# A change to a kernel

A Trainium2 kernel in raw Bass. Each change is traced through the code before it is run; then its result is given, and at the end why.

## The inputs

From the reference program:

~~~python
D_MODEL = 1024
BATCH = 1
SEQ = 1024
DEPTH = 1
DEC_BATCH = 8
DEC_SEQ = 4
PAST_LEN = 512
PAGE_SIZE = 128
N_META = 16
MIX_WIDTH = D_MODEL
POOL_WIDTH = MIX_WIDTH // 2
POOL_WINDOWS = (2, 4, 8, 16)
POOL_GROUP = POOL_WIDTH // len(POOL_WINDOWS)
POOL_HIST = max(POOL_WINDOWS) - 1
ATTN_WIDTH = MIX_WIDTH - POOL_WIDTH
HEAD_DIM = 64
N_HEADS = ATTN_WIDTH // HEAD_DIM
SB_BLOCK = 128
SB_BIAS_HI = -2.0
SB_BIAS_LO = -9.0
N_GROUPS = 4
EXPERTS_PER_GROUP = 8
N_EXPERTS = N_GROUPS * EXPERTS_PER_GROUP
TOP_K = 2
D_EXPERT = D_MODEL // 2
MOE_BLOCK = 64
EPS = 1e-6
kernel_name = 'hymba_pool_stickbreak_hmoe_step'
_drawn_inputs = setup_inputs
def setup_inputs(seed: int = 0) -> dict:
    key = jax.random.key(seed)
    ks = jax.random.split(key, 24)
    f32 = jnp.float32
    n_pages = PAST_LEN // PAGE_SIZE
    n_used = DEC_BATCH * n_pages
    n_phys = n_used + n_used // 4
    nrm = lambda k, shape, s: jax.random.normal(k, shape, f32) * s
    page_table = jax.random.permutation(ks[5], n_phys)[:n_used].reshape(DEC_BATCH, n_pages).astype(jnp.int32)
    sb_bias = jnp.broadcast_to(jnp.linspace(SB_BIAS_HI, SB_BIAS_LO, N_HEADS, dtype=f32), (DEPTH, N_HEADS)) + nrm(ks[20], (DEPTH, N_HEADS), 0.05)
    return {
        'x_prompt': nrm(ks[0], (BATCH, SEQ, D_MODEL), 1.0),
        'x_sample': nrm(ks[1], (DEC_BATCH, DEC_SEQ, D_MODEL), 1.0),
        'cache_k': nrm(ks[2], (DEPTH, n_phys, PAGE_SIZE, N_HEADS, HEAD_DIM), 1.0),
        'cache_v': nrm(ks[3], (DEPTH, n_phys, PAGE_SIZE, N_HEADS, HEAD_DIM), 1.0),
        'state_pool': nrm(ks[4], (DEPTH, DEC_BATCH, POOL_HIST, POOL_WIDTH), 1.0),
        'page_table': page_table,
        'meta_tokens': nrm(ks[6], (N_META, D_MODEL), 1.0),
        'norm_mix': 1.0 + nrm(ks[7], (DEPTH, D_MODEL), 0.02),
        'w_in': nrm(ks[8], (DEPTH, D_MODEL, POOL_WIDTH + 3 * ATTN_WIDTH), D_MODEL ** -0.5),
        'g_q': 1.0 + nrm(ks[9], (DEPTH, HEAD_DIM), 0.02),
        'g_k': 1.0 + nrm(ks[10], (DEPTH, HEAD_DIM), 0.02),
        'sb_bias': sb_bias,
        'w_pool': nrm(ks[11], (DEPTH, len(POOL_WINDOWS), POOL_GROUP, POOL_GROUP), POOL_GROUP ** -0.5),
        'pool_scale': 1.0 + nrm(ks[12], (DEPTH, POOL_WIDTH), 0.02),
        'w_out': nrm(ks[13], (DEPTH, MIX_WIDTH, D_MODEL), MIX_WIDTH ** -0.5),
        'norm_ffn': 1.0 + nrm(ks[14], (DEPTH, D_MODEL), 0.02),
        'w_group': nrm(ks[15], (DEPTH, D_MODEL, N_GROUPS), D_MODEL ** -0.5),
        'w_expert': nrm(ks[16], (DEPTH, D_MODEL, N_EXPERTS), D_MODEL ** -0.5),
        'w_gate': nrm(ks[17], (DEPTH, N_EXPERTS, D_MODEL, D_EXPERT), D_MODEL ** -0.5),
        'w_up': nrm(ks[18], (DEPTH, N_EXPERTS, D_MODEL, D_EXPERT), D_MODEL ** -0.5),
        'w_down': nrm(ks[19], (DEPTH, N_EXPERTS, D_EXPERT, D_MODEL), D_EXPERT ** -0.5),
    }
def setup_inputs(seed=0):
    import zlib
    import numpy as np
    out = dict(_drawn_inputs(seed))
    spreads = {}
    factors = {'g_q': 23.775, 'pool_scale': 2.938, 'norm_ffn': 3.341}
    for name, (base, spread) in spreads.items():
        noise = np.random.default_rng([zlib.crc32(name.encode()), seed]).standard_normal(out[name].shape)
        drawn = base * np.exp(spread * noise) if base else spread * noise
        out[name] = __import__('jax').numpy.asarray(drawn.astype(out[name].dtype))
    for name, factor in factors.items():
        out[name] = (out[name] * factor).astype(out[name].dtype)
    return out
~~~

## The kernel

This version passes the check below. Parts that the changes do not touch are left out, as marked.

~~~python
import math
import concourse.bass as bass
from concourse import mybir
F32 = mybir.dt.float32
F32R = mybir.dt.float32r
I32 = mybir.dt.int32
U32 = mybir.dt.uint32
ACT = mybir.ActivationFunctionType
ALU = mybir.AluOpType
AXX = mybir.AxisListType.X
P = 128
D = 1024
KT = D // P
SEQ, META = 1024, 16
TP = SEQ + META
DB, DS = 8, 4
# ... lines 17 to 20 left out
LAST = NT - 1
TAILP = TP - P * LAST
H, HD = 8, 64
HP = H // 2
PW = 512
AW = H * HD
# ... lines 27 to 29 left out
PAST, PAGE = 512, 128
NPG = PAST // PAGE
EPS = 1e-6
CG = 256
NK = TP
SQ = 4
# ... lines 36 to 68 left out
def hybrid_step(nc, x_prompt, x_sample, cache_k, cache_v, state_pool, page_table, meta_tokens,
# ... lines 70 to 74 left out
    def place(name, shape, dtype, at):
        size = 4
        for n in shape[1:]:
            size *= n
        size = -(-size // 32) * 32
        assert base <= at and at + size <= end, (name, at, size, end)
        return nc.alloc_sbuf_tensor_at(name, shape, dtype, offset=at), at + size
    at_x = base
    xh, at = place("xh", [P, KT, T], F32R, at_x)
    xl, at_w = place("xl", [P, KT, T], F32R, at)
    w_raw, w_hi, w_lo = [], [], []
    at = at_w
    for i in range(2):
        for lst, nm, dt in ((w_raw, "w_raw", F32), (w_hi, "w_hi", F32R), (w_lo, "w_lo", F32R)):
            tns, at = place(f"{nm}{i}", [P, KT, CG], dt, at)
            lst.append(tns)
    at_q = at
    cat, at = place("cat", [P, LAST, 2, KT, P], F32R, at_x)
    cat_tail, at = place("cat_tail", [P, 2, KT, ROWS[-1]], F32R, at)
# ... lines 94 to 100 left out
    vv, at_m = place("vv", [P, NT, AW], F32, at)
    xt = []
    at = at_m
# ... lines 104 to 109 left out
    for i in range(2):
        tns, at = place(f"sq{i}", [P, CG], F32, at)
        sq.append(tns)
    for i in range(NKN):
        tns, at = place(f"kn{i}", [P, CG], F32, at)
# ... lines 115 to 133 left out
    smp_mask, at = place("smp_mask", [P, DB // SQ, ROWS[-1]], F32, at)
# ... lines 135 to 140 left out
    pt_sb, at = place("pt_sb", [1, DB * NPG], I32, at)
    at_u = at
    u_ext, at = place("u_ext", [P, NG, 16 + TP], F32, at_m)
    es, at = place("es", [P, NG, DB, 20], F32, at)
    d_tail, at = place("d_tail", [P, NG, ROWS[-1]], F32, at)
    wsmall = []
    for i in range(2):
        tns, at = place(f"wsmall{i}", [P, DB, 20], F32, at)
        wsmall.append(tns)
    assert at <= at_c
    wsum, at = [], at_u
    for i in range(2):
        tns, at = place(f"wsum{i}", [P, 16 + TP], F32, at)
        wsum.append(tns)
    NVS = 4
    v_up = [place(f"v_up{i}", [P, AW], F32, at_u + 4 * AW * i)[0] for i in range(NVS)]
    unseen, at = place("unseen", [P, NK], F32, at_w)
    qz, at = place("qz", [P, HP, DB, 32], F32, at)
    dv_tail, at = place("dv_tail", [TAILP, AW], F32, at)
    o_sb, at = place("o_sb", [P, AW], F32, at)
    NARROW = 4 * P
    keep, qT_sum, at_keep, at_sum = [], [], [], []
    for i in range(2):
        at_keep.append(at)
        tns, at = place(f"keep{i}", [P, 2 * NK], F32, at)
        keep.append(tns)
    for i in range(2):
        at_sum.append(at)
        tns, at = place(f"qsum{i}", [P, 2, NT, P], F32, at)
        qT_sum.append(tns)
    assert at <= at_q, (at, at_q)
    smp_keep, at = place("smp_keep", [P, NKS + 1], F32, at_keep[0] + 8 * NARROW)
    assert at <= at_keep[1]
    smp_w, at = place("smp_w", [P, NKS], F32, at_keep[1] + 8 * NARROW)
    assert at <= at_sum[0]
    smp_wT, at = place("smp_wT", [P, NPG + 1, P], F32, at_sum[0] + 4 * NARROW)
    assert at <= at_sum[1]
    slot = 4 * PAGE * SQ * NPG
    at_k = [at_u, at_m + 512]
    pgk = [place(f"pgk{i}", [PAGE, SQ, NPG, P], F32, at_k[i])[0] for i in range(2)]
    pgv = [place("pgv0", [PAGE, SQ, AW], F32, at_m + 512 + slot)[0], vv[:, NPG:NPG + SQ, :]]
    assert at_m + 512 + 2 * slot <= at_m + 4 * NG * (16 + TP) and NARROW == P * NPG
    kTs = [x[:, :, NARROW:NARROW + PAST] for x in (qT, kT)]
    w_r, at = place("w_r", [P, KT, NGRP + NE], F32, at_u + 4 * D)
    lg, at_b = place("lg", [P, NT, NGRP + NE], F32, at)
    xmid, at_e = place("xmid", [P, NT, D], F32, at_q)
# ... lines 187 to 196 stand in the diff
            tns, at = place(f"{nm}{n}", [P, KT, OCOLS[n][1]], F32R, at)
            lst.append(tns)
    assert at <= at_q
    assert at_m + 512 + 2 * w_part <= at_c and at_e + 2 * w_part <= at_m + 512
    size = 4 * KT * F
    at_cat, at_wo, at_xm = [[at + size * j for j in range(n)] for at, n in ((at_x, 4), (at_w, 3), (at_q, 3))]
    at_ring = [at_cat[0], at_cat[1], at_xm[0], at_cat[2], at_xm[1]] + at_wo + [at_cat[3], at_xm[2]]
    NWS = len(at_ring)
    w_ring = [place(f"w_ring{n}", [P, KT, F], F32, at)[0] for n, at in enumerate(at_ring)]
    assert 3 * size == 6 * 8 * KT * P
    assert at_w + 3 * size <= at_q and at_q + 3 * size <= at_e + size
    xg, xeT, yo = [], [], []
    at = at_e + size
    for i in range(2):
        tns, at = place(f"xg{i}", [P, D], F32, at)
        xg.append(tns)
    at_x2 = at
    for i in range(2):
        tns, at = place(f"xeT{i}", [P, KT, CAP], F32, at)
        xeT.append(tns)
    at_a = at
    assert at_a + 6400 <= at_ss
    at = at_c
    for i in range(2):
        tns, at = place(f"yo{i}", [CAP, D], F32, at)
        yo.append(tns)
    zrow, _ = place("zrow", [CAP, D], F32, at_c)
    hT, at = place("hT", [P, FT, CAP], F32, at_u)
    sgl, at = place("sgl", [CAP, F], F32, at)
    hid, at = place("hid", [CAP, F], F32, at)
    gffn, at = place("gffn", [P, D], F32, at_u)
    nT = [place(f"nT{i}", [P, KT, P], F32, at_e + 4 * D * i)[0] for i in range(2)]
    junk2, at = place("junk2", [P, D], F32, at_e + 8 * D)
    assert at <= at_e + size
    def table(at, limit, shapes):
        found = []
        for nm, shape, dt in shapes:
            tns, at = place(nm, shape, dt, at)
            found.append(tns)
        assert at <= limit, (at, limit)
        return found
# ... lines 238 to 240 left out
    (before, ones, io_row, io4, io8, jt, tok, prow, gmx, goh, gex, gw, oh, mx, gt, rk, tr, rsum, eb, bsum) = table(at_a, at_ss, (
        ("before", [P, P], F32), ("ones", [P, P], F32), ("io_row", [P, P], F32), ("io4", [P, NGRP], F32),
        ("io8", [P, EPG], F32), ("jt", [P, OVMAX], F32), ("tok", [P, NT], F32), ("prow", [P, 1], F32), ("gmx", [P, NT], F32),
        ("goh", [P, NT, NGRP], F32), ("gex", [P, NT, NGRP], F32), ("gw", [P, NT], F32), ("oh", [P, 2, NT, EPG], F32),
        ("mx", [P, 2, NT], F32), ("gt", [P, 2, NT], F32), ("rk", [P, 2, NT], F32), ("tr", [P, 2, NT], F32),
        ("rsum", [P, NT], F32), ("eb", [P, NT, NE], F32), ("bsum", [P, NT, NE], F32)))
# ... lines 247 to 259 left out
    def proj_ps(s):
        return bank[:, 2 + s % 4, 0:CG]
# ... lines 262 to 301 left out
    NSG = DB // SQ
    NKEY = NSG * HP
# ... lines 304 to 306 left out
    def smp_turn(g):
        return key_turn(HP * g + HP - 1) + 2
    TURNED, SUMMED, SUMMED_2, O_TURNED = 2, 3, 5, 6
# ... lines 310 to 318 left out
    for i in range(NU + 2):
        for k in range(NKEY):
            if i == key_turn(k):
                ring += [(("keys", k, j), "act" if j % 2 == 0 else "dve") for j in range(SQ)]
        for g in range(NSG):
            if i == smp_turn(g) + TURNED:
                ring += [(("weights", g, j), "act") for j in range(2)]
            if i == smp_turn(g) + O_TURNED:
# ... lines 327 to 333 left out
    def turned(*what):
        return ring_at[what] + 1
    def copied(*what):
        return freed_by(ring_at[what])[1]
    def smp_out(part, g, rows):
        lo = TAILP + SQ * DS * g
        return cat_tail[rows, part, HP:KT, lo:lo + SQ * DS].rearrange("p c (b j) -> p b c j", j=DS)
    SMP_STEP = P - 2 * DS
    def smp_in(n, half, rows):
        v = bank[rows, 4 + n % 2, 0:HP * SMP_STEP].rearrange("p (c n) -> p c n", n=SMP_STEP)
        wide = bank[rows, 4 + n % 2, :].rearrange("p (c b e) -> p b c e", c=HP, e=32)
        return wide[:, 0:SQ, :, DS * half:DS * half + DS]
# ... lines 346 to 399 left out
    s_t = sem("banks_transposed")
# ... lines 401 to 404 left out
    s_avs = sem("sample_values_summed")
# ... lines 406 to 412 left out
    s_wold = [sem(f"w_out_loaded{n}") for n in range(NO)]
    s_woh = sem("w_out_hi_ready")
    s_wol = sem("w_out_lo_ready")
# ... lines 416 to 420 left out
    s_zr = sem("zero_rows_ready")
# ... lines 422 to 459 left out
    s_pool = sem("pool_chain")
# ... lines 461 to 482 left out
    def tile_done(t):
        return wsteps.index((NO - 1, t)) + 1
# ... lines 485 to 501 left out
    k_scr = nc.dram_tensor("k_scr", [DB, NPG, PAGE, AW], F32).ap()
    v_scr = nc.dram_tensor("v_scr", [DB, NPG, PAGE, AW], F32).ap()
# ... lines 504 to 538 left out
    def weights_of(b, i, j):
        w = w_ring[slot_of(b, i, j)][:, :, :]
        return w if j < 2 else w.rearrange("p (f a) n -> p f (a n)", a=KT // FT)
# ... lines 542 to 565 left out
    with nc.allow_non_contiguous_dma(reason="small vectors and broadcasts"), blk as block:
        @block.sync
        def _(sp):
# ... lines 569 to 581 left out
            def load_w(n):
                kind, half = order[n]
                c = first_col[kind] + half * CG
# ... lines 585 to 587 left out
                sp.dma_start(w_raw[n % 2][:, :, :], w_in_v[:, :, c:c + CG]).then_inc(s_wld[n % 2], 16)
            def copy_page(n):
                src, dst = ((cache_k, k_scr), (cache_v, v_scr))[n // (DB * NPG)]
                b, j = n // NPG % DB, n % NPG
                page = sp.value_load(pt_sb[0:1, b * NPG + j:b * NPG + j + 1], min_val=0, max_val=cache_k.shape[0] - 1)
# ... lines 593 to 615 left out
            for s in range(NS):
# ... lines 617 to 626 left out
                if kind == "v":
                    sp.wait_ge(s_v, s + 1)
                    sp.dma_start(v_all[row0(t):row0(t) + r, half * CG:half * CG + CG],
                                 vv[0:r, t, half * CG:half * CG + CG]).then_inc(s_vst, 16)
                elif kind == "k":
                    m = s - NV
                    sp.wait_ge(s_kn, m + 1)
                    sp.dma_start(k_all[row0(t):row0(t) + r, half * CG:half * CG + CG],
# ... lines 635 to 648 left out
                if s >= NV:
                    while pages < min(2 * DB * NPG, 2 * (s - NV + 1)):
# ... lines 651 to 656 left out
            sp.wait_ge(s_cp, 16 * 2 * DB * NPG)
            def load_keys(k):
                g, hp = k // HP, k % HP
                if k >= 2:
                    sp.wait_ge(s_t, turned("keys", k - 2, SQ - 1))
                for b in range(SQ):
                    src = k_scr[SQ * g + b].rearrange("j p f -> p j f")[:, :, P * hp:P * hp + P]
                    sp.dma_start(pgk[k % 2][:, b, :, :], src).then_inc(s_kld[k % 2], 16)
            def load_values(n):
                g, c = n // NPG, n % NPG
                if n >= 2:
                    sp.wait_ge(s_avs, SQ * (n - 1))
                src = v_scr[SQ * g:SQ * g + SQ, c].rearrange("b p f -> p b f")
                sp.dma_start(pgv[n % 2][:, :, :], src).then_inc(s_vld[n % 2], 16)
            sp.wait_ge(s_uscr, 16)
            sp.dma_start(pool_s[:, HIST - DS:HIST, :],
                         u_scr.rearrange("(b s) w -> b s w", s=DS)).then_inc(s_ust, 16)
            sp.wait_ge(s_d, NG)
            load_keys(0)
            sp.wait_ge(s_pm, NUS)
            load_keys(1)
            load_values(0)
            for k in range(2, 4):
                load_keys(k)
            sp.wait_ge(s_ava, NARROW_FROM)
            sp.wait_ge(s_avb, NARROW_FROM)
            load_values(1)
            for k in range(4, NKEY):
                load_keys(k)
            sp.wait_ge(s_t, turned("keys", NKEY - 1, SQ - 1))
            for n in range(2, NPG):
                load_values(n)
            def load_w_out(n):
                lo, cols = OCOLS[n]
                sp.dma_start(wo_raw[n][:, :, :], w_out_v[:, :, lo:lo + cols]).then_inc(s_wold[n], 16)
            sp.wait_ge(s_cst2, 16 * NCONST)
            sp.wait_ge(s_ust, 48)
            load_w_out(0)
            for n in range(NPG, NSG * NPG):
                load_values(n)
            sp.wait_ge(s_ava, NU)
            sp.wait_ge(s_avb, NU)
            load_w_out(1)
            for t in tiles:
                lo = P * t - META
                if t == 0:
                    sp.dma_start(xmid[0:META, 0, :], meta_tokens).then_inc(s_xr[t], 16)
                    sp.dma_start(xmid[META:P, 0, :], x_prompt[0, 0:P - META, :]).then_inc(s_xr[t], 16)
                elif t < LAST:
                    sp.dma_start(xmid[:, t, :], x_prompt[0, lo:lo + P, :]).then_inc(s_xr[t], 32)
                else:
                    sp.dma_start(xmid[0:TAILP, t, :], x_prompt[0, lo:SEQ, :]).then_inc(s_xr[t], 16)
# ... lines 709 to 715 stand in the diff
            sp.dma_start(w_r[:, :, 0:NGRP], w_group.rearrange("(p kt) e -> p kt e", p=P)).then_inc(s_wr, 16)
            sp.dma_start(w_r[:, :, NGRP:NGRP + NE], w_expert.rearrange("(p kt) e -> p kt e", p=P)).then_inc(s_wr, 16)
            def load_half(j, e, b, i, half):
                part = (gate_v, up_v, down_v)[j][slice(e, e + 1) if type(e) is int else bass.ds(e, 1)].rearrange("a p k f -> (a p) k f")
                dst = weights_of(b, i, j)
                h = dst.shape[1] // 2
                k = slice(h * half, h * half + h)
                sp.dma_start(dst[:, k, :], part[:, k, :]).then_inc(s_wl[slot_of(b, i, j)][half], 16)
            def load_part(q):
                b, j = parts[q]
                for half in range(2):
                    free_part(q, half)
                    load_half(j, b, b, b % 2, half)
            def free_part(q, half):
                if q >= NWS:
                    b, j = parts[q - NWS]
                    sp.wait_ge(s_dp if j == 2 else s_gp, used(b, half))
            def load_pair(q):
                for half in range(2):
                    for p in (q, q + 1):
                        b, j = parts[p]
                        free_part(p, half)
                        load_half(j, b, b, b % 2, half)
            def load_further(e, b, i):
                sp.wait_ge(s_gp, 8 * b - 8)
                for half in range(2):
                    for j in range(2):
                        load_half(j, e, b, i, half)
                sp.wait_ge(s_dp, 8 * b - 8)
                for half in range(2):
                    load_half(2, e, b, i, half)
            sp.wait_ge(s_zr, 2)
            sp.dma_start(n_scr[T:NY, :], zrow[:, :]).then_inc(s_yst, 16)
            sp.dma_start(y_all[T:NY, :], zrow[:, :]).then_inc(s_yst, 16)
            for t in range(NT):
                r = ROWS[t]
                if t == LAST:
                    sp.wait_ge(s_wo, len(wsteps))
                    load_part(5)
                sp.wait_ge(s_n2, t + 1)
                sp.dma_start(n_scr[row0(t):row0(t) + r, :], xg[t % 2][0:r, :]).then_inc(s_nst[t % 2], 16)
# ... lines 757 to 792 left out
        def _(pool):
# ... lines 794 to 818 left out
            pool.wait_ge(s_xT, NT)
            for i in range(NKN):
                pool.wait_ge(s_kst[i], 16 * len([m for m in range(2 * NT) if m % NKN == i]))
            chain.link(pool.memset(u_ext[:, :, 0:16], 0.0))
            pool.memset(es[:, :, :, 0:1], 0.0).then_inc(s_pad, 1)
            pool.wait_ge(s_pr, ends[6])
            pool.wait_ge(s_wlo, 7)
            chain.link(pool.memset(unseen[:, :], 0.0))
            pool.affine_select(out=unseen[:, NK - P:NK], in_=unseen[:, NK - P:NK], compare_op=ALU.is_gt, fill=1.0,
                               base=0, pattern=[[-1, P]], channel_multiplier=1).then_inc(s_unseen, 1)
            pool.memset(qz[:, :, :, :], 0.0).then_inc(s_pad, 1)
            v_step(LAST)
            pool.wait_ge(s_dv, NT)
            pool.wait_ge(s_mask, 2)
            def diff(g):
                w = WINDOWS[g]
                pool.wait_ge(s_uc, u_copies(3 * g + 2))
                pool.wait_ge(s_ut, g + 1)
                src, n = u_ext[:, g, :], 1
                srcs = es[:, g, :, :]
                k = 0
                while n < w:
                    dst, dsts = wsum[k % 2], wsmall[k % 2]
                    chain.done(pool.tensor_tensor(dst[:, 2 * n - 1:16 + TP], src[:, 2 * n - 1:16 + TP],
                                                  src[:, n - 1:16 + TP - n], ALU.add))
                    chain.done(pool.tensor_tensor(dsts[:, :, 2 * n - 1 + 1:20], srcs[:, :, 2 * n - 1 + 1:20],
                                                  srcs[:, :, n:20 - n], ALU.add))
                    chain.settle()
                    src, srcs, n, k = dst, dsts, 2 * n, k + 1
                u, lo = u_ext[:, g, 16:16 + TP], PIECES[2][0]
                sums = src[:, 16:16 + TP]
                tail = d_tail[:, g, TAILP:TAILP + TS].rearrange("p (b j) -> p b j", j=DS)
                chain.done(pool.tensor_tensor(sums[:, 0:w - 1], sums[:, 0:w - 1], rcnt[:, 0:w - 1], ALU.mult))
                chain.done(pool.tensor_scalar(sums[:, w - 1:TP], sums[:, w - 1:TP], 1.0 / w, None, ALU.mult))
                chain.done(pool.tensor_scalar(tail, srcs[:, :, 16:20], 1.0 / w, None, ALU.mult))
                chain.settle()
                chain.done(pool.tensor_tensor(d_tail[:, g, 0:TAILP], sums[:, lo:TP], u[:, lo:TP], ALU.subtract))
                chain.done(pool.tensor_tensor(tail, tail, es[:, g, :, 16:20], ALU.subtract))
                chain.settle()
                pool.tensor_tensor(u[:, 0:lo], sums[:, 0:lo], u[:, 0:lo], ALU.subtract).then_inc(s_d, 1)
                pool.wait_ge(s_d, g + 1)
            for g in range(NG):
                diff(g)
            pool.wait_ge(s_wo, NT)
            pool.memset(lg[:, LAST, :], 0.0).then_inc(s_zr, 1)
            pool.memset(zrow[:, :], 0.0).then_inc(s_zr, 1)
            pool.wait_ge(s_zr, 2)
            chain.link(pool.memset(ones[:, :], 1.0))
            chain.link(pool.memset(before[:, :], 1.0))
            chain.link(pool.affine_select(out=before[:, :], in_=before[:, :], compare_op=ALU.is_gt, fill=0.0,
                                          base=0, pattern=[[1, P]], channel_multiplier=-1))
            for out, pattern, first, mult in ((tok[:, :], [[P, NT]], -T, 1), (io4[:, :], [[1, NGRP]], -NGRP, 0),
                                              (io8[:, :], [[1, EPG]], -EPG, 0), (io_row[:, :], [[1, P]], 0, 0),
                                              (jt[:, :], [[CAP, OVMAX]], CAP, 0)):
                chain.link(pool.iota(out, pattern, base=first, channel_multiplier=mult,
                                     allow_small_or_imprecise_dtypes=True))
            pool.iota(prow[:, :], [[0, 1]], base=T, channel_multiplier=1,
                      allow_small_or_imprecise_dtypes=True).then_inc(s_tbl, 1)
            def rows_named(b, further):
                return (tab[:, b:b + 1] if b < NE else further[b % 2][:, 0:1]).bitcast(U32)
            def gather(b):
                i = b % 2
                pool.wait_ge(s_ix, 1 if b < NE else b - NE + 2)
                if b >= 2:
                    pool.wait_ge(s_xt, b - 1)
                pool.indirect_dma_start(out=xg[i][0:CAP, :], out_offset=None, in_=n_scr,
                                        in_offset=bass.IndirectOffsetOnAxis(ap=rows_named(b, gidx), axis=0),
                                        bounds_check=T - 1, oob_is_err=False).then_inc(s_gl[i], 16)
            def scatter(b):
                pool.wait_ge(s_ya, b + 1)
                pool.wait_ge(s_yd, b + 1)
                if b >= NE:
                    pool.wait_ge(s_sx2, b - NE + 1)
                pool.indirect_dma_start(out=y_all,
                                        out_offset=bass.IndirectOffsetOnAxis(ap=rows_named(b, sidx), axis=0),
                                        in_=yo[b % 2][:, :], in_offset=None, compute_op=ALU.add,
                                        bounds_check=NY - 1).then_inc(s_sc, 16)
            def moved(b):
                if b < NE - 3 or b >= NE:
                    pool.wait_ge(s_gl[(b + 3) % 2], 16 * ((b + 3) // 2 + 1))
                pool.wait_ge(s_sc, 16 * (b + 1))
            for i in range(2):
                pool.wait_ge(s_nst[i], 16 * len(range(i, NT, 2)))
            pool.wait_ge(s_yst, 16 * (NT + 2))
            for b in range(3):
                gather(b)
            for b in range(NE - 1):
                if b + 3 < NE:
# ... lines 907 to 924 left out
        def _(act):
# ... lines 926 to 957 left out
            for s in range(NS + 4):
# ... lines 959 to 963 left out
                if s < NV:
# ... lines 965 to 967 left out
                    act.activation(vv[0:r, t, half * CG:half * CG + CG], proj_ps(s)[0:r, :], ACT.Copy).then_inc(s_v, 1)
# ... lines 969 to 989 left out
            def keep_head(u, a):
# ... lines 991 to 996 left out
                if u >= 2:
                    act.wait_ge(s_t, turned("sum", u - 2, len(groups(u - 2)) - 1))
# ... lines 999 to 1038 left out
            def keep_past(g):
                act.wait_ge(s_zp, HP * SQ * (g + 1))
# ... lines 1041 to 1044 left out
            def copy_keys(k, j):
                n = ring_at["keys", k, j]
                act.wait_ge(s_t, turned("keys", k, j))
                if k >= 2:
                    act.wait_ge(s_zp, SQ * (k - 1))
                act.activation(kTs[k % 2][:, j, :], bank[:, 4 + n % 2, :], ACT.Copy).then_inc(s_te, 1)
            def copy_sample_weights(g):
                for j in range(2):
                    n = ring_at["weights", g, j]
                    act.wait_ge(s_t, turned("weights", g, j))
                    if g >= 1:
                        act.wait_ge(s_avs, SQ * NPG * g)
                    if j == 0:
                        act.activation(smp_wT[:, 0:NPG, :], t_ps(n), ACT.Copy).then_inc(s_te, 1)
                    else:
                        act.activation(smp_wT[0:ROWS[-1], NPG, :], t_ps(n)[0:ROWS[-1], 0, :], ACT.Copy).then_inc(s_te, 1)
            def copy_sample_o(g):
                act.wait_ge(s_avs, SQ * NPG * (g + 1))
                if g >= 1:
                    act.wait_ge(s_t, turned("smp", g - 1))
                act.activation(o_sb[:, :], o_smp_ps, ACT.Copy).then_inc(s_os, 1)
            def hi_sample(g):
                n = ring_at["smp", g]
                act.wait_ge(s_t, turned("smp", g))
                for half in range(2):
                    rows = slice(64 * half, 64 * half + 64)
                    last = act.activation(smp_out(HI, g, rows), smp_in(n, half, rows), ACT.Copy)
                last.then_inc(s_osh, 1)
            def pooling_hi(n):
                act.wait_ge(s_cst2, 16 * NCONST)
                act.wait_ge(s_pm, pool_count(n))
                for g, piece in pool_slots[n]:
                    src = pool_ps(g, piece)
                    if piece < 2:
                        last = act.activation(cat[:, 4 * piece:4 * piece + 4, HI, g, :], src.rearrange("p (t n) -> p t n", n=P),
                                              ACT.Copy, scale=pscale[:, g:g + 1])
                    else:
                        last = act.activation(cat_tail[:, HI, g, :], src[:, 0:ROWS[-1]], ACT.Copy, scale=pscale[:, g:g + 1])
                last.then_inc(s_ph, 1)
            def copy_sums(u):
                for j, group in enumerate(groups(u)):
                    n = ring_at["sum", u, j]
                    act.wait_ge(s_t, turned("sum", u, j))
                    if u == 0:
                        act.wait_ge(s_pr, NS + NUS)
                    if j == 0 and u >= 2:
                        act.wait_ge(s_ava, u - 1)
                        act.wait_ge(s_avb, u - 1)
                    a, c, many = group[0]
                    keys = P if c < LAST else TAILP
                    src = t_ps(n)[0:keys, 0:many * len(group), :]
                    dst = qT_sum[u % 2][0:keys, a, c:c + many, :]
                    if len(group) == 2:
                        src = src.rearrange("p (a c) n -> p a c n", a=2)
                        dst = qT_sum[u % 2][0:keys, :, c:c + many, :]
                    act.activation(dst, src, ACT.Identity, bias=one_col[0:keys, 0:1], scale=-1.0).then_inc(s_te, 1)
            def hi_o(t):
                act.wait_ge(s_ava, last_unit(t) + 1)
                act.wait_ge(s_avb, last_unit(t) + 1)
                r = P if t < LAST else TAILP
                act.activation(cat_tile(HI, t)[:, HP:KT, 0:r], o_ps(t)[:, :, 0:r], ACT.Copy).then_inc(s_oh, 1)
# ... lines 1106 to 1112 stand in the diff
                act.activation(wo_hi[n][:, :, :], wo_raw[n][:, :, :], ACT.Copy).then_inc(s_woh, 1)
            for i in range(NU + 3):
                for g in range(NSG):
                    if i == key_turn(HP * g) + 2:
                        keep_new(g)
                    if i == smp_turn(g):
                        keep_past(g)
                if 0 < i < NU:
                    keep_head(i, 0)
                for k in range(NKEY):
                    if i == key_turn(k):
                        copy_keys(k, 0)
                if 0 < i < NU:
                    keep_head(i, 1)
                for k in range(NKEY):
                    if i == key_turn(k):
                        copy_keys(k, 2)
                for g in range(NSG):
                    if i == smp_turn(g) + TURNED:
                        copy_sample_weights(g)
                    if i == smp_turn(g) + O_TURNED:
                        hi_sample(g)
                if 1 <= i <= NU:
                    copy_sums(i - 1)
                if 2 <= i < NU + 2 and i - 2 == last_unit(units[i - 2][0]):
                    hi_o(units[i - 2][0])
                if pool_slot(i) is not None:
                    pooling_hi(pool_slot(i))
# ... lines 1141 to 1147 stand in the diff
            def exps(q):
                lo, hi = BATCHES[q]
                act.wait_ge(s_gx, 2 * q + 1)
                act.activation(gex[:, lo:hi, :], gex[:, lo:hi, :], ACT.Exp).then_inc(s_ge, 1)
                act.wait_ge(s_gx, 2 * q + 2)
                act.activation(gt[:, 1, lo:hi], gt[:, 1, lo:hi], ACT.Exp).then_inc(s_ge, 1)
            for t in range(NT + 1):
                if t >= 1:
                    i, r = t - 1, ROWS[t - 1]
                    act.wait_ge(s_n2T, i + 1)
                    if i >= 2:
                        act.wait_ge(s_lgp, i - 1)
                    act.activation(nT[i % 2][:, :, 0:r], norm_ps(i)[:, :, 0:r], ACT.Copy).then_inc(s_n2c, 1)
                if t < NT:
                    r, c = ROWS[t], slice(t % 2, t % 2 + 1)
                    act.wait_ge(s_xm, tile_done(t))
                    if t >= 1:
                        act.wait_ge(s_ssq2, t)
                    act.activation(junk2[0:r, :], xmid[0:r, t, :], ACT.Square, accum_out=ss[0:r, c]).then_inc(s_ssq2, 1)
                    act.wait_ge(s_ms2, t + 1)
                    act.activation(rs[0:r, c], ss[0:r, c], ACT.Sqrt).then_inc(s_rms2, 1)
                if t == 5:
                    exps(0)
                if t == LAST:
                    exps(1)
            exps(2)
            def block_left(b, i):
                act.wait_ge(s_xt, b + 1)
                since(act, s_gp, 8 * b - 8)
                act.activation(xeT[i][:, 0:KT // 2, :], xT_ps[:, 0:KT // 2, 0:CAP], ACT.Copy).then_inc(s_xe, 1)
            def silu(b, i):
                act.wait_ge(s_gp, 8 * b + 8)
                since(act, s_h, b)
                act.activation(sgl[:, :], gate_ps(i), ACT.Silu).then_inc(s_si, 1)
            def copy_hidden(b):
                act.wait_ge(s_hT, b + 1)
                since(act, s_dp, 8 * b)
                act.activation(hT[:, :, :], hT_ps, ACT.Copy).then_inc(s_hl, 1)
            def left_rows(b, i):
                act.wait_ge(s_dp, 8 * b + 8)
                since(act, s_sc, 16 * b - 16)
# ... lines 1189 to 1216 left out
        def _(dve):
# ... lines 1218 to 1291 left out
            for g in range(NSG):
                chain.link(dve.tensor_scalar(pflt[:, 3:4], pflt[:, 1:2], float(DS), float(TAILP + DS * SQ * g), ALU.mult, ALU.add))
# ... lines 1294 to 1342 left out
            def sample_weights(g):
# ... lines 1344 to 1351 left out
                if g >= 1:
                    dve.wait_ge(s_t, turned("weights", g - 1, 1))
                dve.tensor_tensor(smp_w[:, :], smp_keep[:, 1:NKS + 1], smp_keep[:, 0:NKS], ALU.subtract).then_inc(s_am, 1)
            def copy_keys(k, j):
                n = ring_at["keys", k, j]
                dve.wait_ge(s_t, turned("keys", k, j))
                if k >= 2:
                    dve.wait_ge(s_zp, SQ * (k - 1))
                dve.tensor_copy(kTs[k % 2][:, j, :], bank[:, 4 + n % 2, :]).then_inc(s_td, 1)
            def lo_sample(g):
                n = ring_at["smp", g]
                dve.wait_ge(s_osh, g + 1)
                for half in range(2):
                    rows = slice(64 * half, 64 * half + 64)
                    last = dve.tensor_tensor(smp_out(LO, g, rows), smp_in(n, half, rows),
                                             smp_out(HI, g, rows).bitcast(F32), ALU.subtract)
                    if half == 0:
                        chain.link(last)
                last.then_inc(s_td, 1)
            def lo_o(t):
                r = P if t < LAST else TAILP
                dve.wait_ge(s_oh, tiles.index(t) + 1)
                dve.tensor_tensor(cat_tile(LO, t)[:, HP:KT, 0:r], o_ps(t)[:, :, 0:r],
                                  cat_tile(HI, t)[:, HP:KT, 0:r].bitcast(F32), ALU.subtract).then_inc(s_ol, 1)
            def split_out_lo(n):
                dve.wait_ge(s_woh, n + 1)
                dve.tensor_tensor(wo_lo[n][:, :, :], wo_raw[n][:, :, :], wo_hi[n][:, :, :].bitcast(F32),
                                  ALU.subtract).then_inc(s_wol, 1)
            for i in range(NU + 3):
                if pool_slot(i - 1) is not None:
                    pool_lo(pool_slot(i - 1))
                if i == SPREAD:
                    spread_queries()
                for k in range(NKEY):
                    if i == key_turn(k):
                        copy_keys(k, 1)
                if i < NU:
                    multiply(i, 0)
                for k in range(NKEY):
                    if i == key_turn(k):
                        copy_keys(k, 3)
                if i < NU:
                    multiply(i, 1)
                for g in range(NSG):
                    if i == smp_turn(g):
                        sample_weights(g)
                    if i == smp_turn(g) + O_TURNED:
# ... lines 1399 to 1405 stand in the diff
            def over(ap, n):
                return ap.rearrange("p (x a) -> p x a", x=1).to_broadcast([ap.shape[0], n, ap.shape[1]])
            def first_best(out, best, least, values, steps_, tiles_, n):
                chain.link(dve.reduce_max(best, values, axis=AXX))
                chain.link(dve.tensor_tensor(out, values, wide(best, n), ALU.is_equal))
                chain.link(dve.tensor_tensor(out, out, over(steps_[:, :], tiles_), ALU.mult))
                chain.link(dve.tensor_reduce(least, out, axis=AXX, op=ALU.min))
                chain.link(dve.tensor_tensor(out, over(steps_[:, :], tiles_), wide(least, n), ALU.is_equal))
            def by_group(ap):
                return ap.rearrange("p t (g x) -> p t g x", x=1).to_broadcast([P, ap.shape[1], NGRP, EPG])
            def by_expert(ap):
                return ap.rearrange("p t (x e) -> p t x e", x=1).to_broadcast([P, ap.shape[1], NGRP, EPG])
            def mark(q):
                lo, hi = BATCHES[q]
                ts, n = slice(lo, hi), hi - lo
                if q == 0:
                    dve.wait_ge(s_tbl, 1)
                dve.wait_ge(s_lg, hi)
                group = goh[:, ts, :]
                first_best(group, gmx[:, ts], rsum[:, ts], lg[:, ts, 0:NGRP], io4, n, NGRP)
                dve.tensor_tensor(gex[:, ts, :], lg[:, ts, 0:NGRP], wide(gmx[:, ts], NGRP), ALU.subtract).then_inc(s_gx, 1)
                chain.link(dve.tensor_tensor(tmp32[:, 0:n, :].rearrange("p t (g e) -> p t g e", g=NGRP),
                                             lg[:, ts, NGRP:NGRP + NE].rearrange("p t (g e) -> p t g e", g=NGRP),
                                             by_group(group), ALU.mult))
                chain.link(dve.reduce_sum(le[:, 0:n, :], tmp32[:, 0:n, :].rearrange("p t (g e) -> p t e g", g=NGRP), axis=AXX))
                first_best(oh[:, 0, ts, :], mx[:, 0, ts], rsum[:, ts], le[:, 0:n, :], io8, n, EPG)
                chain.link(dve.scalar_tensor_tensor(out=le[:, 0:n, :], in0=oh[:, 0, ts, :], scalar=-3.0e38, in1=le[:, 0:n, :],
                                                    op0=ALU.mult, op1=ALU.add))
                first_best(oh[:, 1, ts, :], mx[:, 1, ts], rsum[:, ts], le[:, 0:n, :], io8, n, EPG)
                dve.tensor_tensor(gt[:, 1, ts], mx[:, 1, ts], mx[:, 0, ts], ALU.subtract).then_inc(s_gx, 1)
                for k in range(2):
                    chain.done(dve.tensor_tensor(ek[:, k, 0:n, :].rearrange("p t (g e) -> p t g e", g=NGRP),
                                                 by_expert(oh[:, k, ts, :]), by_group(group), ALU.mult))
                chain.settle()
                last = dve.tensor_tensor(eb[:, ts, :], ek[:, 0, 0:n, :], ek[:, 1, 0:n, :], ALU.add)
                for t in range(lo, min(hi, LAST)):
                    chain.link(last)
                    if t == 0:
                        last = dve.tensor_copy(bsum[:, 1, :], eb[:, 0, :])
                    else:
                        last = dve.tensor_tensor(bsum[:, t + 1, :], bsum[:, t, :], eb[:, t, :], ALU.add)
# ... lines 1447 to 1491 left out
            for s, (n, t) in enumerate(wsteps):
# ... lines 1493 to 1501 left out
                if n == NO - 1:
# ... lines 1503 to 1533 left out
            def block_right(b, i):
                dve.wait_ge(s_xt, b + 1)
                since(dve, s_gp, 8 * b - 8)
                dve.tensor_copy(xeT[i][:, KT // 2:KT, :], xT_ps[:, KT // 2:KT, 0:CAP]).then_inc(s_xc, 1)
# ... lines 1538 to 1618 left out
        def _(pe):
            def transpose_x(t):
# ... lines 1621 to 1627 left out
                for k in range(KT):
# ... lines 1629 to 1637 left out
            def project(s):
# ... lines 1639 to 1647 left out
                for k in range(KT):
                    for j, (a, b) in enumerate(((xh, w_hi), (xh, w_lo), (xl, w_hi))):
                        last = pe.matmul(proj_ps(s)[0:r, :], a[:, k, row0(t):row0(t) + r], b[n % 2][:, k, :],
                                         start=(k == 0 and j == 0), stop=(k == KT - 1 and j == 2))
# ... lines 1652 to 1680 left out
            def project_u(i):
# ... lines 1682 to 1692 left out
                for k in range(KT):
                    for j, (a, b) in enumerate(((w_hi, xh), (w_hi, xl), (w_lo, xh))):
                        last = pe.matmul(wide_ps(s)[:, 0:cols], a[n % 2][:, k, c:c + P], b[:, k, lo:lo + cols],
                                         start=(k == 0 and j == 0), stop=(k == KT - 1 and j == 2))
# ... lines 1697 to 1742 left out
            def past_keys(k):
                hp = k % HP
                pe.wait_ge(s_kld[k % 2], 16 * SQ * (k // 2 + 1))
                for b in range(SQ):
                    n = ring_at["keys", k, b]
                    free_bank(n)
                    for j in range(NPG):
                        last = pe.transpose(t_ps(n)[:, j, :], pgk[k % 2][:, b, j, :], ident[:, :])
                    last.then_inc(s_t, 1)
            def new_scores(g):
# ... lines 1753 to 1756 left out
                for hp in range(HP):
                    last = pe.matmul(z_new_ps, qz[:, hp, SQ * g:SQ * g + SQ, :].rearrange("p b e -> p (b e)"),
                                     kT[:, hp, row0(LAST):T], start=(hp == 0), stop=(hp == HP - 1))
                last.then_inc(s_zn, 1)
            def past_scores(k):
                g, hp = k // HP, k % HP
                pe.wait_ge(s_te, copied("keys", k, SQ - 2))
                pe.wait_ge(s_td, copied("keys", k, SQ - 1))
                if hp == 0 and g >= 1:
                    pe.wait_ge(s_sgp, g)
                for b in range(SQ):
                    rows = slice(32 * b, 32 * b + 32)
                    pe.matmul(z_past_ps[rows, :], qz[:, hp, SQ * g + b, :], kTs[k % 2][:, b, :],
                              start=(hp == 0), stop=(hp == HP - 1)).then_inc(s_zp, 1)
            def transpose_sample(g):
# ... lines 1772 to 1774 left out
                for c in range(NPG):
                    last = pe.transpose(t_ps(n)[:, c, :], smp_w[:, P * c:P * c + P], ident[:, :])
                last.then_inc(s_t, 1)
                n = ring_at["weights", g, 1]
                free_bank(n)
                pe.transpose(t_ps(n)[0:ROWS[-1], 0, :], smp_w[:, PAST:NKS], ident[:, :]).then_inc(s_t, 1)
            def sum_sample(g, pages):
                if 0 in pages:
# ... lines 1783 to 1785 left out
                    pe.matmul(o_smp_ps, smp_wT[0:ROWS[-1], NPG, :], vv[0:ROWS[-1], LAST, :], start=True, stop=False)
                for c in pages:
                    n = NPG * g + c
                    pe.wait_ge(s_vld[n % 2], 16 * (n // 2 + 1))
                    for b in range(SQ):
                        rows = slice(32 * b, 32 * b + 32)
                        pe.matmul(o_smp_ps[rows, :], smp_wT[:, c, rows], pgv[n % 2][:, b, :],
                                  start=False, stop=(c == NPG - 1)).then_inc(s_avs, 1)
            def transpose_sample_o(g):
# ... lines 1795 to 1800 left out
                last.then_inc(s_t, 1)
            def transpose_sums(u, js):
                for j, group in enumerate(groups(u)):
                    if j in js:
# ... lines 1805 to 1808 left out
                        for a, c, many in group:
                            for i in range(c, c + many):
                                keys = P if i < LAST else TAILP
                                last = pe.transpose(t_ps(n)[0:keys, k, :], keep_of(u, a)[:, P * i:P * i + keys],
                                                    ident[:, :])
                                k += 1
                        last.then_inc(s_t, 1)
            def sum_values(u, part):
# ... lines 1817 to 1830 left out
                for c, keys in (ch[0:half], ch[half:])[part]:
# ... lines 1832 to 1836 left out
                    for p, a, h in pairs:
                        rows = slice(64 * a, 64 * a + 64)
                        head = 2 * p + a
                        v = (dv_tail if c == LAST else vv[:, c, :])[0:keys, HD * head:HD * head + HD]
                        if u != TAIL:
                            x, n = qT_sum[u % 2][0:keys, a, c, :], P
                        else:
                            x, n = qT_sum[u % 2][0:keys, h // 4, c, 32 * (h % 4):32 * (h % 4) + TAILP], TAILP
# ... lines 1845 to 1848 left out
            def out_product(s):
                n, t = wsteps[s]
                r = ROWS[t]
                if s == 0:
                    pe.wait_ge(s_sg, 2 * NU)
                    pe.wait_ge(s_td, copied("smp", NSG - 1))
# ... lines 1855 to 1857 left out
                if s == [m for m, _ in wsteps].index(n):
                    pe.wait_ge(s_woh, n + 1)
                    pe.wait_ge(s_wol, n + 1)
                if bank_free(s):
                    pe.wait_ge(s_xm, bank_free(s))
                for k in range(KT):
                    for j, (a, b) in enumerate(((HI, wo_hi), (HI, wo_lo), (LO, wo_hi))):
                        last = pe.matmul(out_ps(s)[0:r, :], cat_tile(a, t)[:, k, 0:r], b[n][:, k, :],
                                         start=(k == 0 and j == 0), stop=(k == KT - 1 and j == 2))
# ... lines 1867 to 1876 left out
            for i in range(NU + 2):
                if 0 < i < NU:
                    scores(i)
                for k in range(NKEY):
# ... lines 1881 to 1886 left out
                for g in range(NSG):
                    if i == smp_turn(g) + TURNED:
                        transpose_sample(g)
                    if i == smp_turn(g) + SUMMED:
                        sum_sample(g, (0, 1))
                    if i == smp_turn(g) + SUMMED_2:
                        sum_sample(g, (2, 3))
                    if i == smp_turn(g) + O_TURNED:
# ... lines 1895 to 1907 left out
            def logits(t):
# ... lines 1909 to 1914 left out
                for k in range(KT):
                    last = pe.matmul(logit_ps(t)[0:r, :], nT[t % 2][:, k, 0:r], w_r[:, k, :],
                                     start=(k == 0), stop=(k == KT - 1))
                last.then_inc(s_lgp, 1)
            def transpose_norm(t):
# ... lines 1920 to 1923 left out
                for k in range(KT):
# ... lines 1925 to 1950 left out
            for s in range(2, len(wsteps)):
# ... lines 1952 to 1955 left out
                if n == NO - 1 and t >= 1:
# ... lines 1957 to 1968 left out
            def transpose_block(b, i, gathered):
# ... lines 1970 to 1973 left out
                for k in range(KT):
# ... lines 1975 to 1978 left out
            def gate_up_product(b, i, half):
# ... lines 1980 to 1986 left out
                for k in range(KT // 2 * half, KT // 2 * (half + 1)):
                    first, ends = k == 0, k == KT - 1
# ... lines 1989 to 2091 left out
~~~

## The check

Each version is built for the chip and then run in the instruction-level simulator with its race detector on. The run must end, and the outputs must be finite and agree with the reference within bounds. A version can fail by a data race, a semaphore race, a deadlock, NaN or inf, wrong values, a read of memory that it has not written, or a refusal by the build. The simulator fills memory that was never written with NaN and refuses most reads of bytes that still belong to an earlier tile.

## Change 1, to the kernel above

~~~diff
--- before.py
+++ after.py
@@ -187,10 +187,10 @@
     w_part = 4 * KT * CG
     OCOLS = [(0, CG), (CG, 2 * CG), (3 * CG, CG)]
     NO = len(OCOLS)
-    at_o = [at_m + 512, at_e, at_m + 512]
+    at_o = [at_m + 512, at_e, at_m + 512 + w_part]
     wo_raw = [place(f"wo_raw{n}", [P, KT, OCOLS[n][1]], F32, at_o[n])[0] for n in range(NO)]
-    wo_hi = [place("wo_hi0", [P, KT, CG], F32R, at_m + 512 + w_part)[0]]
-    wo_lo = [place("wo_lo0", [P, KT, CG], F32R, at_u)[0]]
+    wo_hi = [place("wo_hi0", [P, KT, CG], F32R, at_u)[0]]
+    wo_lo = [place("wo_lo0", [P, KT, CG], F32R, at_o[0])[0]]
     at = at_w
     for n in range(1, NO):
         for lst, nm in ((wo_hi, "wo_hi"), (wo_lo, "wo_lo")):
@@ -709,7 +709,7 @@
                     sp.dma_start(xmid[TAILP:TAILP + TS, t, :],
                                  x_sample.rearrange("b s d -> (b s) d")).then_inc(s_xr[t], 16)
                 if t == tiles[1]:
-                    sp.wait_ge(s_wol, 1)
+                    sp.wait_ge(s_avs, SQ * NPG * NSG)
                     load_w_out(2)
             sp.wait_ge(s_wo, NT)
             sp.dma_start(gffn[:, :], norm_ffn.to_broadcast([P, D])).then_inc(s_wr, 16)
@@ -1106,7 +1106,7 @@
             def split_out_hi(n):
                 act.wait_ge(s_wold[n], 16)
                 if n == 0:
-                    act.wait_ge(s_avs, SQ * NPG * NSG)
+                    act.wait_ge(s_t, turned("keys", NKEY - 1, SQ - 1))
                 elif n == 1:
                     act.wait_ge(s_ava, NU)
                     act.wait_ge(s_avb, NU)
@@ -1141,7 +1141,7 @@
                 for g in range(NSG):
                     if i == smp_turn(g) + SUMMED_2:
                         copy_sample_o(g)
-                if i == smp_turn(NSG - 1) + O_TURNED:
+                if i == smp_turn(NSG - 1) + 2:
                     split_out_hi(0)
             for n in range(1, NO):
                 split_out_hi(n)
@@ -1399,7 +1399,7 @@
                         lo_sample(g)
                 if 2 <= i < NU + 2 and i - 2 == last_unit(units[i - 2][0]):
                     lo_o(units[i - 2][0])
-                if i == smp_turn(NSG - 1) + O_TURNED:
+                if i == smp_turn(NSG - 1) + 2:
                     split_out_lo(0)
             def wide(ap, n):
                 return ap.rearrange("p (a x) -> p a x", x=1).to_broadcast([ap.shape[0], ap.shape[1], n])
~~~

### Trace

1. The diff in order.
 - Placement: `wo_raw2` moves from `at_m + 512` to `at_m + 512 + w_part`; `wo_hi0` moves to `at_u`; `wo_lo0` moves to `at_o[0]`, on top of `wo_raw0`.
 - SP: before `load_w_out(2)`, the wait `s_wol >= 1` becomes `s_avs >= SQ * NPG * NSG`.
 - ACT: inside `split_out_hi(0)`, the `s_avs` wait becomes `s_t >= turned("keys", NKEY - 1, SQ - 1)`.
 - ACT and DVE: both halves of split 0 move from turn `smp_turn(1) + 6` to `smp_turn(1) + 2`.

2. Bytes. `w_part = 4*8*256 = 8192` and `slot = 4*128*4*4 = 8192`. Key slot `pgk0` is `at_u..+8192`, `pgk1` is `at_m+512..+8704`, and `pgv0` is `at_m+8704..+16896`. After the change `wo_hi0` lies on `pgk0`, `wo_raw0` and `wo_lo0` lie on `pgk1`, and `wo_raw2` lies on `pgv0`. All four are `[P, KT, 256]` with 4-byte elements, so each fits its slot exactly. The bound `at_m + 512 + 2 * w_part <= at_c` covers `wo_raw2`.

3. Does the ACT write of `wo_hi0` meet a reader of `pgk0`? NKEY is 8. The last user of `pgk0` is k=6, and `past_keys` ends each bank with `last.then_inc(s_t, 1)`. The new wait is for the turn of key 7, bank 3, which PE issues after key 6. The Trainium skill (the TensorE page) states that matmuls complete in program order, so all reads of `pgk0` are over. The key DMAs into it landed before PE read them through `s_kld`. The older tenants `wsum` and `v_up` precede `load_keys(0)`, which already overwrote those bytes. This wait is the right one for the new address.

4. Does dropping the `s_avs` wait expose `pgv0`? `wo_hi0` no longer lies there. `wo_raw2` does, and its DMA now waits for `s_avs >= 4*4*2 = 32`. `sum_sample` increments once per page matmul, 16 per group, so 32 means every read of `pgv0`, whose last page is n=6, is finished. Page 6's own DMA was awaited by PE through `s_vld[0]`. The slot is free.

5. `wo_raw0` is loaded after SP's wait for key 7, which frees `pgk1`; that is unchanged. `split_out_lo(0)` now computes `wo_lo = wo_raw - wo_hi` with the output exactly over in0. The shapes, steps and element sizes are equal, so each element is read before its own place is written. The overlap hazard described for the 2-port mode concerns partial overlap, and `tensor_tensor` has no such mode. The ACT read of `wo_raw0` is complete, because DVE waits for `s_woh >= 1`. Nothing reads `wo_raw0` afterwards. The tensor is F32R and is written by a compute instruction, so matmul gets an operand of the same type as before.

6. Removed wait `s_wol >= 1`: it kept `wo_raw2` from overwriting `wo_raw0` before DVE read it. The two no longer share bytes, so nothing is left to protect.

7. Deadlock with the earlier turn? ACT at turn `smp_turn(1)+2` waits for `s_wold[0] >= 16`. SP reaches that load after key 7 and after `load_values(2)` and `(3)`, which need `s_avs >= 4` and `>= 8`. Those values come from `sum_sample(0, (0, 1))` at turn `smp_turn(0)+3`. `smp_turn(1)` follows `smp_turn(0)` by four key turns, so `smp_turn(0)+3` is earlier than `smp_turn(1)+2` for any increasing `key_turn`. The values pages 4 to 7 are loaded after `load_w_out(0)`, but ACT does not need them at this point. The old wait `s_avs >= 32` would have deadlocked here, and it was replaced.

8. Cross-engine order at that turn: on ACT, split 0 is the last item of the iteration, after `copy_sample_weights` and `copy_sums(i-1)`. On DVE, `split_out_lo(0)` also closes the iteration. ACT's printed items of turn i need DVE products of turn i or earlier, such as `sample_weights(1)` at `smp_turn(1)`. DVE therefore waits only for ACT work that does not need DVE's next turn. No cycle appears in the printed lines.

9. Of the later tenants of `at_u`, `gffn`, `w_r` and `lg` come after `s_wo >= NT`, the same guard that `wo_lo0` had there. `wo_hi0` has the same last readers, the products of n=0.

10. Later tenants from `at_e + size` in the printed lines: `xg0` and `xg1` take 8192 bytes, then come two `xeT`, then the tables at `at_a`. The assert gives `at_e + size <= at_m + 512`; with `qT`, `kT` and `vv` packed from `at_q` the two would be equal. `xg` then lies on `wo_lo0`. It is a normalised tile stored after a tile's n=2 product, and PE completes in order, so the n=0 products are past.

11. Can Pool's tables (`ones`, `before`), written after `s_wo >= NT`, meet `wo_raw2`, which split 2 still has to read? With CAP 128 the two `xeT` fill 8192 bytes and `at_a` lies past `wo_raw2` in that layout; with a smaller CAP it overlaps. The value of CAP is left out. In the overlap case, `s_wo` at 9 needs more products than free banks under `bank_free(s)`, hence at least one `s_xm` from DVE, and DVE would have done split 2 first if its splits precede the `wsteps` loop. That placement is also left out. The printed lines show no failure, but this is the least certain place.

12. `xeT` itself is written only in the expert blocks, after every n=2 product, so `wo_raw2` is dead by then. PE's waits `s_woh >= n + 1` and `s_wol >= n + 1` keep their values, and the increment order 0, 1, 2 is kept.

13. Forecast: a pass. The riskiest new access is ACT's early write of `wo_hi0` over `pgk0`, closed by `act.wait_ge(s_t, turned("keys", NKEY - 1, SQ - 1))`. `wo_raw2` over `pgv0` is closed by the new `s_avs` wait. The remaining doubt is a data race between `wo_raw2` and the Pool tables.

Verdict before the run: it passes the check (chance of passing: 80 in 100).

### Result

The version failed with a data race.

~~~text
RaceCondition: Single-core race (core 0)
WRITE(ones_164) without proper synchronization with prior op READ(wo_raw2_126) which is Activation instruction #391, but this WRITE is only synchronized with Activation instructions through #389.
Prior Instruction I-3790 : ACT Activation wait:S[w_out_loaded2]>=16 out=[dt.float32r@wo_hi2_131_set:[[2048, 128], [1, 2048]]] in=[dt.float32@wo_raw2_126_set:[[2048, 128], [1, 2048]], 0, 1, 0] func=ActivationFunctionType.Copy  update:S[w_out_hi_ready]++1
Current Instruction I-1985 :  PL Memset wait:S[zero_rows_ready]>=2 out=[dt.float32@ones_164_set:[[128, 128], [1, 128]]] mode=Const constant=1065353216  update:S[pool_chain]++1
~~~

## Trying a fix

Step 11 found it: Pool's `ones_164` overwrites `wo_raw2_126` while Activation #391 may read it; Pool is synchronized through #389 only. `s_wo >= NT` covers the former tenant `wo_hi0`, not split 2. Pool needs `s_wol >= NO`, which follows DVE's read and, through `s_woh`, ACT's.

~~~diff
--- before.py
+++ after.py
@@ -864,4 +864,5 @@
             pool.memset(zrow[:, :], 0.0).then_inc(s_zr, 1)
             pool.wait_ge(s_zr, 2)
+            pool.wait_ge(s_wol, NO)
             chain.link(pool.memset(ones[:, :], 1.0))
             chain.link(pool.memset(before[:, :], 1.0))
~~~

The third `s_wol` increment follows both reads of `wo_raw2`, so every Pool table write after it is ordered. Each split increments once, so `NO` is reachable. A cycle would need split 2 to depend on `s_tbl`, but `mark(0)` needs logits of tiles whose n=2 products already need that split. `s_zr` is signalled before the new wait. The remaining risk is a left-out writer on these bytes or an order in DVE's left-out lines. Chance of passing: 89 in 100.

The patched version passed the check.

The run confirms that the new wait orders the reported pair and that the build and values hold; the patched version was not run on a chip. It cures the fault and keeps all of change 1. It gives up the overlap of Pool's table writes with split 2. The forecast's case against a cycle rests partly on left-out lines, those that call `mark(0)`; the run ended without one. No printed line shows another place to mend.

## Why change 1 failed

A write over reused bytes must be ordered after the last use of those bytes by the buffer that lies there now, on every engine. The rule is backed by the message, and the Trainium skill (The Big Picture) calls unsynced concurrent access to the same memory a real hazard.

Before the change `wo_raw2` ended at `at_m + 512 + w_part`, below the tables, and `wo_hi0` held the bytes above it, so the n=0 products were the last use to wait for. On a chip, `ones` or other table values could enter `wo_hi2` or `wo_lo2` (not run).

The trace in hindsight. Step 11 reached the right pair and then talked itself out of it: "DVE would have done split 2 first if its splits precede the `wsteps` loop". No printed wait connects `s_wo >= 9` to split 2. Those products need only the n=0 weights, and `s_woh >= n + 1` asks for more only at the first product of a later n. The place of DVE's later splits is left out, but the message shows that no chain of waits, `s_xm` included, ordered ACT's split 2 before Pool's write.

The step also leaned on "With CAP 128". The layout could be tested. With `qT`, `kT` and `vv` packed, `at_e + size` equals `at_m + 512`. `ones` then starts 8192 + 64*CAP + 512 bytes after `at_m + 512`, and `wo_raw2` ends 16384 bytes after it. They overlap for any CAP below 120. `MOE_BLOCK = 64` suggests such a CAP, which would place `ones` 12800 bytes after `at_m + 512`, inside `wo_raw2`.

Step 13 named this race as the remaining doubt but ranked it under a pass. Step 6 looked only for the sharing that the removed wait had protected, not for the buffers that come after `wo_raw2` on its new bytes. The patched version puts the missing order at the first Pool table write.

To carry over. When a buffer moves into bytes another buffer held, list the later writers of those bytes and check that their waits cover the new buffer's last readers on every engine. A wait such as `s_wo >= NT`, sized for the old tenant's readers, need not do so.
